# Row-packed correction matmuls for the logits and indexer scores, with query heads of the second attention processed in pairs

A Trainium2 kernel in Tile, reviewed for correctness before it was run.

## The reference

~~~python
import math
import jax, jax.numpy as jnp
from jax import lax
import numpy as np
D_MODEL = 1024
BATCH = 1
SEQ = 2048
DEPTH = 1
HEAD_DIM = 64
A_HEADS = 4
A_VDIM = 2 * HEAD_DIM
B_HEADS = 8
B_KV_HEADS = 2
B_GROUP = B_HEADS // B_KV_HEADS
IDX_HEADS = 8
IDX_DIM = 64
TOPK_MAX = 256
N_BUCKETS = 32
MAX_DISTANCE = 128
D_FF = 2816
CONV_W = 3
Q_BLOCK = 128
EPS = 1e-6
MIX_WIDTH = A_HEADS * A_VDIM + B_HEADS * HEAD_DIM
IN_SIZES = (A_HEADS * 2 * HEAD_DIM, A_HEADS * 2 * HEAD_DIM, A_HEADS * A_VDIM,
            B_HEADS * HEAD_DIM, B_KV_HEADS * HEAD_DIM, B_KV_HEADS * HEAD_DIM,
            IDX_HEADS * IDX_DIM, IDX_DIM, IDX_HEADS)
IN_COLS = sum(IN_SIZES)
kernel_name = 'hybrid_diffattn_dsa_convffn_block'
def rms_norm(x, g):
    xf = x.astype(jnp.float32)
    y = xf * lax.rsqrt(jnp.mean(xf * xf, axis=-1, keepdims=True) + EPS)
    return (y * g.astype(jnp.float32)).astype(x.dtype)
def t5_bucket(rel):
    n = jnp.maximum(rel, 0)
    max_exact = N_BUCKETS // 2
    nf = jnp.maximum(n, 1).astype(jnp.float32)
    large = max_exact + (jnp.log(nf / max_exact) / math.log(MAX_DISTANCE / max_exact)
                         * (N_BUCKETS - max_exact)).astype(jnp.int32)
    large = jnp.minimum(large, N_BUCKETS - 1)
    return jnp.where(n < max_exact, n, large)
def diff_attention(q, k, v, lam, lam_init, subln_g, bias_a):
    B_, S_, H, _, Dh = q.shape
    E = v.shape[-1]
    nb = S_ // Q_BLOCK
    kpos = jnp.arange(S_)
    scale = Dh ** -0.5
    def block(i):
        start = i * Q_BLOCK
        qb = lax.dynamic_slice_in_dim(q, start, Q_BLOCK, axis=1)
        qpos = start + jnp.arange(Q_BLOCK)
        rel = qpos[:, None] - kpos[None, :]
        bias = jnp.transpose(bias_a[t5_bucket(rel)], (2, 0, 1))
        logits = jnp.einsum('bthcd,bshcd->bhcts', qb, k).astype(jnp.float32) * scale
        logits = logits + bias[None, :, None].astype(jnp.float32)
        logits = jnp.where((rel >= 0)[None, None, None], logits, -jnp.inf)
        p = jax.nn.softmax(logits, axis=-1)
        attn = p[:, :, 0] - lam * p[:, :, 1]
        return jnp.einsum('bhts,bshe->bthe', attn.astype(v.dtype), v)
    out = lax.map(block, jnp.arange(nb))
    out = jnp.moveaxis(out, 0, 1).reshape(B_, S_, H, E)
    out = rms_norm(out, subln_g) * (1.0 - lam_init)
    return out.reshape(B_, S_, H * E)
def dsa_attention(q, k, v, iq, ik, iw, bias_b):
    B_, S_, HB, Dh = q.shape
    G = k.shape[2]
    R = HB // G
    topk = min(TOPK_MAX, S_ // 4)
    nb = S_ // Q_BLOCK
    kpos = jnp.arange(S_)
    scale = Dh ** -0.5
    def block(i):
        start = i * Q_BLOCK
        qb = lax.dynamic_slice_in_dim(q, start, Q_BLOCK, axis=1)
        iqb = lax.dynamic_slice_in_dim(iq, start, Q_BLOCK, axis=1)
        iwb = lax.dynamic_slice_in_dim(iw, start, Q_BLOCK, axis=1)
        qpos = start + jnp.arange(Q_BLOCK)
        causal = qpos[:, None] >= kpos[None, :]
        s_h = jax.nn.relu(jnp.einsum('bthd,bsd->bths', iqb, ik).astype(jnp.float32))
        score = jnp.einsum('bth,bths->bts', iwb.astype(jnp.float32), s_h)
        score = jnp.where(causal[None], score, -jnp.inf)
        _, idx = lax.top_k(score, topk)
        valid = idx <= qpos[None, :, None]
        kg = jax.vmap(lambda a, ix: a[ix])(k, idx)
        vg = jax.vmap(lambda a, ix: a[ix])(v, idx)
        qg = qb.reshape(B_, Q_BLOCK, G, R, Dh)
        logits = jnp.einsum('btgrd,btkgd->btgrk', qg, kg).astype(jnp.float32) * scale
        bias = bias_b[t5_bucket(qpos[None, :, None] - idx)]
        bias = jnp.transpose(bias.reshape(B_, Q_BLOCK, topk, G, R), (0, 1, 3, 4, 2))
        logits = jnp.where(valid[:, :, None, None, :], logits + bias.astype(jnp.float32), -jnp.inf)
        p = jax.nn.softmax(logits, axis=-1)
        o = jnp.einsum('btgrk,btkgd->btgrd', p.astype(vg.dtype), vg)
        return o.reshape(B_, Q_BLOCK, HB * Dh)
    out = lax.map(block, jnp.arange(nb))
    return jnp.moveaxis(out, 0, 1).reshape(B_, S_, HB * Dh)
def causal_dwconv(u, w, b):
    S_ = u.shape[1]
    up = jnp.pad(u, ((0, 0), (CONV_W - 1, 0), (0, 0)))
    y = b
    for j in range(CONV_W):
        y = y + up[:, j:j + S_] * w[j]
    return y
def setup_inputs(seed: int = 0) -> dict:
    key = jax.random.key(seed)
    ks = jax.random.split(key, 24)
    f32 = jnp.float32
    def nrm(k, shape, s):
        return jax.random.normal(k, shape, f32) * s
    L = DEPTH
    return {
        'x': nrm(ks[0], (BATCH, SEQ, D_MODEL), 1.0),
        'c': nrm(ks[1], (BATCH, D_MODEL), 1.0),
        'w_ada': nrm(ks[2], (L, D_MODEL, 6 * D_MODEL), 0.5 * D_MODEL ** -0.5),
        'b_ada': nrm(ks[3], (L, 6 * D_MODEL), 0.01),
        'g_attn': 1.0 + nrm(ks[4], (L, D_MODEL), 0.01),
        'w_in': nrm(ks[5], (L, D_MODEL, IN_COLS), D_MODEL ** -0.5),
        'q_norm_a': 1.0 + nrm(ks[6], (L, HEAD_DIM), 0.01),
        'k_norm_a': 1.0 + nrm(ks[7], (L, HEAD_DIM), 0.01),
        'q_norm_b': 1.0 + nrm(ks[8], (L, HEAD_DIM), 0.01),
        'k_norm_b': 1.0 + nrm(ks[9], (L, HEAD_DIM), 0.01),
        'lam_vecs': nrm(ks[10], (L, 4, HEAD_DIM), 0.1),
        'subln_a': 1.0 + nrm(ks[11], (L, A_VDIM), 0.01),
        'w_out': nrm(ks[12], (L, MIX_WIDTH, D_MODEL), MIX_WIDTH ** -0.5),
        'g_ffn': 1.0 + nrm(ks[13], (L, D_MODEL), 0.01),
        'w_up': nrm(ks[14], (L, D_MODEL, 2 * D_FF), D_MODEL ** -0.5),
        'conv_w': nrm(ks[15], (L, CONV_W, 2 * D_FF), CONV_W ** -0.5),
        'conv_b': nrm(ks[16], (L, 2 * D_FF), 0.01),
        'w_down': nrm(ks[17], (L, D_FF, D_MODEL), D_FF ** -0.5),
        'rel_bias': nrm(ks[18], (N_BUCKETS, A_HEADS + B_HEADS), 0.5),
    }
def reference(x, c, w_ada, b_ada, g_attn, w_in, q_norm_a, k_norm_a, q_norm_b, k_norm_b,
              lam_vecs, subln_a, w_out, g_ffn, w_up, conv_w, conv_b, w_down, rel_bias):
    B_, S_, _ = x.shape
    split_points = [int(v) for v in np.cumsum(IN_SIZES)[:-1]]
    bias_a = rel_bias[:, :A_HEADS]
    bias_b = rel_bias[:, A_HEADS:]
    for l in range(DEPTH):
        lam_init = 0.8 - 0.6 * math.exp(-0.3 * l)
        mod = jax.nn.silu(c) @ w_ada[l] + b_ada[l]
        sh_a, sc_a, gt_a, sh_f, sc_f, gt_f = jnp.split(mod, 6, axis=-1)
        h = rms_norm(x, g_attn[l]) * (1.0 + sc_a[:, None]) + sh_a[:, None]
        proj = h @ w_in[l]
        aq, ak, av, bq, bk, bv, iq, ik, iw = jnp.split(proj, split_points, axis=-1)
        aq = rms_norm(aq.reshape(B_, S_, A_HEADS, 2, HEAD_DIM), q_norm_a[l])
        ak = rms_norm(ak.reshape(B_, S_, A_HEADS, 2, HEAD_DIM), k_norm_a[l])
        av = av.reshape(B_, S_, A_HEADS, A_VDIM)
        bq = rms_norm(bq.reshape(B_, S_, B_HEADS, HEAD_DIM), q_norm_b[l])
        bk = rms_norm(bk.reshape(B_, S_, B_KV_HEADS, HEAD_DIM), k_norm_b[l])
        bv = bv.reshape(B_, S_, B_KV_HEADS, HEAD_DIM)
        iq = iq.reshape(B_, S_, IDX_HEADS, IDX_DIM)
        iw = iw * (IDX_HEADS * IDX_DIM) ** -0.5
        lv = lam_vecs[l].astype(jnp.float32)
        lam = jnp.exp(jnp.sum(lv[0] * lv[1])) - jnp.exp(jnp.sum(lv[2] * lv[3])) + lam_init
        o_a = diff_attention(aq, ak, av, lam, lam_init, subln_a[l], bias_a)
        o_b = dsa_attention(bq, bk, bv, iq, ik, iw, bias_b)
        mixed = jnp.concatenate([o_a, o_b], axis=-1) @ w_out[l]
        x = x + gt_a[:, None] * mixed
        h = rms_norm(x, g_ffn[l]) * (1.0 + sc_f[:, None]) + sh_f[:, None]
        u = causal_dwconv(h @ w_up[l], conv_w[l], conv_b[l])
        u_gate, u_val = jnp.split(u, 2, axis=-1)
        y = (jax.nn.silu(u_gate) * u_val) @ w_down[l]
        x = x + gt_f[:, None] * y
    return x
_drawn_inputs = setup_inputs
def setup_inputs(seed=0):
    import zlib
    import numpy as np
    out = dict(_drawn_inputs(seed))
    spreads = {}
    factors = {'b_ada': 4.817,
     'g_attn': 8.0,
     'q_norm_a': 8.0,
     'k_norm_a': 8.0,
     'q_norm_b': 8.0,
     'k_norm_b': 8.0,
     'lam_vecs': 6.337,
     'subln_a': 8.0,
     'g_ffn': 8.0,
     'conv_b': 8.0,
     'rel_bias': 3.213}
    for name, (base, spread) in spreads.items():
        noise = np.random.default_rng([zlib.crc32(name.encode()), seed]).standard_normal(out[name].shape)
        drawn = base * np.exp(spread * noise) if base else spread * noise
        out[name] = __import__('jax').numpy.asarray(drawn.astype(out[name].dtype))
    for name, factor in factors.items():
        out[name] = (out[name] * factor).astype(out[name].dtype)
    return out
~~~

## The kernel before

This version passed the check below.

Parts that the change does not touch are left out, as marked.

~~~python
import itertools
import math
from contextlib import ExitStack
import numpy as np
import concourse.bass as bass
import concourse.tile as tile
from concourse import mybir
from concourse._compat import with_exitstack
from concourse.masks import make_identity
F32 = mybir.dt.float32
F16 = mybir.dt.float16
BF16 = mybir.dt.bfloat16
I32 = mybir.dt.int32
AF = mybir.ActivationFunctionType
ALU = mybir.AluOpType
AX = mybir.AxisListType
PSUM = bass.MemoryType.PSUM
DRAM = bass.MemoryType.DRAM
P = 128
T = 2048
D = 1024
KD = D // P
TT = 512
NT = T // TT
NB = T // P
FF = 2816
NFC = FF // P
IN_COLS = 2888
TOPK = 256
EPS = 1e-6
NEG = -1e30
NEGS = -1e38
BIG = 2.0 ** 100
LAM0 = 0.8 - 0.6 * math.exp(-0.3 * 0)
EXPM = 0x7F800000
GROUPS = [
# ... lines 37 to 43 left out
FK = [1, 1, 1, 1.2, 1.2, 1]
E0 = dict(M=(0, .1), N=(.1, 1), I=(0, .5), A=(0, .4), B=(.4, .7), C=(.7, 1))
RESTN = 4 + 13 * 9 + 37 + 11 * 5
SMALL = 6
SHORT = 8
ORDER = [4, 5, 3, 0, 1, 2]
NE = 4
BUFS = dict(r2k=7, sq=2, wst=4, k4=4, big=4, ring=10, nb=5, q=4, qi=2, ki=2, hl=3, pT=3, f2k=8, g=12, wu=4, mask=2)
ATT0 = dict(big=6, ring=4, nb=5, q=4, ki=1, hl=3, pT=6)
R_REST = 0.75
R_FIRST = 0.4
RUNS = [(0, 2), (2, 2), (4, 4), (8, 4), (12, 2), (14, 2)]
IW = [None, None, (.5, 1.8), (2, 3), (3, 4), (4, 5)]
# ... lines 57 to 62 left out
def block_kernel(ctx: ExitStack, tc, x, c, w_ada, b_ada, g_attn, w_in, q_norm_a, k_norm_a, q_norm_b, k_norm_b,
# ... lines 64 to 66 left out
    V, S, G, PE = nc.vector, nc.scalar, nc.gpsimd, nc.tensor
    consts = ctx.enter_context(tc.tile_pool(name="consts", bufs=1))
    small = ctx.enter_context(tc.tile_pool(name="small", bufs=SMALL))
    dram = ctx.enter_context(tc.tile_pool(name="dram", bufs=1, space=DRAM))
    def mm_ps(name="mm", w=512):
        return psum.tile([P, 512], F32, name=name, tag="mm", bufs=PSB["mm"])[:, :w]
    def tp_ps(name="tp"):
        tag = "tp" if "tp" in PSB else "mm"
        return psum.tile([P, 512], F32, name=name, tag=tag, bufs=PSB[tag])
    idf = consts.tile([P, P], F32, name="idf")
    make_identity(nc, idf)
    ones_b = consts.tile([P, P], BF16, name="ones_b")
    V.memset(ones_b, 1.0)
    mhalf = consts.tile([P, 8], F32, name="mhalf")
    V.memset(mhalf, -0.5)
    def column(name, n=1):
        return consts.tile([P, n], F32, name=name)
    def stiny(name, n=1, dt=F32):
        return small.tile([P, n], dt, name=name)
# ... lines 86 to 89 left out
    def all_max(pool, out_, in_):
        m = pool.tile([P, P], F32, name="am_b", bufs=2)
# ... lines 92 to 135 left out
    convT = consts.tile([P, 4, 44], F32, name="convT")
    gvec = consts.tile([P, 64], F32, name="gvec")
    gaT, gfT, baT = gvec[:, 0:8], gvec[:, 8:16], gvec[:, 16:64]
    sc = column("sc", 8)
    ones = consts.tile([P, P], F32, name="ones")
    V.memset(ones, 1.0)
    def vec_setup(pool):
        rows = pool.tile([88, P], F32, name="rows", tag="rows", bufs=1)[0:72]
# ... lines 144 to 150 left out
        cT = pool.tile([P, 8], F32, name="cT")
        V.tensor_copy(cT, pt[:, 0:8])
        th = pool.tile([P, 8], F32, name="sc_th")
# ... lines 154 to 156 left out
    def conv_setup(pool):
        for half in range(2):
            crow = pool.tile([88, P], F32, name="crow", tag="rows", bufs=1)
# ... lines 160 to 167 left out
    modT = consts.tile([P, 48], F32, name="modT")
# ... lines 169 to 173 left out
    def hold(bi):
        tc.add_manual_dep(bi.ins, anchor0[bi.ins.engine].name,
                          mybir.DependencyInfo(mybir.DependencyClass.NoSync, mybir.DependencyReason.DATA), reason="order")
    pacing = False
    def pace(bi):
        if pacing and bi.ins.engine in anchor:
            tc.add_manual_dep(bi.ins, anchor[bi.ins.engine].name,
                              mybir.DependencyInfo(mybir.DependencyClass.NoSync, mybir.DependencyReason.DATA), reason="order")
    ada_last = {}
    def ada_load(pool, g, kk):
        if g < 2 and kk == 6:
            wt = ada_last[g]
        elif g < 2 and kk == 0:
            wt = pool.tile([P, 2, D], F32, name="wst", tag="wp", bufs=2)
        else:
            wt = pool.tile([P, 2, D], F32, name="wst", bufs=BUFS["wst"])
# ... lines 190 to 193 left out
    def ada(pool, g):
        acc = pool.tile([P, D], F32, name="ada_acc", tag={1: "wp", 2: "row", 5: "row"}.get(g, "acc"), bufs=2 if g == 1 else 1)
# ... lines 196 to 240 left out
    def w_load(pool, src):
        nk = src.shape[0] // P // 2
        tiles = []
        for i in range(2):
            tiles.append(pool.tile([P, nk, src.shape[1]], F32, name="wst", bufs=BUFS["wst"]))
            nc.sync.dma_start(tiles[i], src[i * nk * P:(i + 1) * nk * P].rearrange("(k p) n -> p k n", p=P))
        return tiles
    def scale_of(mx, s, inv):
        V.tensor_scalar(mx, mx, 1e-30, None, op0=ALU.max)
        e = stiny("prep_e", 1, I32)
# ... lines 251 to 254 left out
    def prep(pool, tiles, dst, w, inv, s_out=None, n2_out=None, done=None, held=False, gain=None):
        nk = tiles[0].shape[1]
        step = max(1, 1024 // w)
        pn = psum.tile([P, 512], F32, name="pn", tag="pn", bufs=2)
# ... lines 259 to 265 left out
        for n_, (i, k0, k1) in enumerate(pieces):
# ... lines 267 to 270 left out
            sq = pool.tile([P, step, w], BF16, name="prep_sq", tag="sq", bufs=BUFS["sq"])
# ... lines 272 to 314 left out
    def h_chunk(pool, xn, k, gp, sp, hT, c0, tag, bufs):
# ... lines 316 to 319 left out
        hf = pool.tile([P, TT], F32, name="h_f", tag=tag, bufs=bufs)
# ... lines 321 to 323 left out
        return a, b
    def acc3(ps, a, b, nk, k0=0, first=True, last=True):
        for k in range(k0, k0 + nk):
            PE.matmul(ps, a(0, k), b(0, k), start=(first and k == k0), stop=False)
            PE.matmul(ps, a(0, k), b(1, k), start=False, stop=False)
            PE.matmul(ps, a(1, k), b(0, k), start=False, stop=(last and k == k0 + nk - 1))
    def split(hi, lo, src, scale):
        S.activation(hi, src, AF.Copy, scale=scale)
        V.scalar_tensor_tensor(lo, src, scale, hi, op0=ALU.mult, op1=ALU.subtract)
    VS = 2.0 ** -14
    QS = 2.0 ** 12
    PB = 14
    inv_in = column("inv_in", 6)
    eps_in = column("eps_in", 6)
    def gain(pool, name, qg, kg):
        t = pool.tile([P, 2], F32, name=name + "_t")
# ... lines 340 to 354 left out
    ka_s = [dram.tile([P, 4, 4, 256], F16, name=f"ka_s{t}") for t in range(NT)]
    va_s = [dram.tile([P, 4, 4, 256], F16, name=f"va_s{t}") for t in range(NT)]
    kb_s = [dram.tile([P, 2, 4, 256], F16, name=f"kb_s{t}") for t in range(NT)]
    vb_s = [dram.tile([P, 2, 4, 128], F16, name=f"vb_s{t}") for t in range(NT)]
    ki_s = [dram.tile([P, 4, 256], F16, name=f"ki_s{t}") for t in range(NT)]
    qa_s = [dram.tile([P, 2048], F16, name=f"qa_s{b}") for b in range(NB)]
    qb_s = [dram.tile([P, 1024], F16, name=f"qb_s{b}") for b in range(NB)]
    qi_s = [dram.tile([P, 4, 1024], F16, name=f"qi_s{t}") for t in range(NT)]
    ot_s = [dram.tile([P, KD, 4, 2, P], F16, name=f"ot_s{t}") for t in range(NT)]
    iw_all = consts.tile([P, NB, 8], F32, name="iw_all")
    def width(g):
        return sum(n for _, n in GROUPS[g][1])
    def w_in_load(pool, g):
        tiles = [pool.tile([P, 4, 512], F32, name="win", bufs=2) for _ in range(2)]
# ... lines 369 to 384 left out
    def head_norm(pool, ps, g, nh, out_, rep=1):
        sq = pool.tile([P, 512], F32, name="hn_sq", tag="h_f", bufs=2)
# ... lines 387 to 399 left out
    def proj_unit(pool, t, g, b, wg, hT):
        name, w, blk = GROUPS[g][0], width(g), 4 * t + b
        d = {}
        def mm():
            ps = mm_ps(w=w)
            acc3(ps, lambda hl, k: hT[:, hl, k, b * P:(b + 1) * P], lambda hl, k: w_at(wg, hl, k, slice(0, w)), KD)
            if name == "av":
                va = pool.tile([P, 4, 2, P], F16, name="p_va", tag="r2k", bufs=BUFS["r2k"])
                split(va[:, :, 0, :], va[:, :, 1, :], ps.rearrange("p (h e) -> p h e", h=4), VS)
                nc.sync.dma_start(va_s[t][:, :, b], va.rearrange("p h l e -> p h (l e)"))
            elif name == "aq":
                d["qn"] = pool.tile([P, 8, 2, 64], F32, name="qn", tag="k4", bufs=BUFS["k4"])
                head_norm(pool, ps, g, 8, d["qn"], rep=2)
            elif name in ("ak", "bq"):
                d["qn"] = pool.tile([P, 8, 64], F32, name="kn", tag="kn", bufs=2)
                head_norm(pool, ps, g, 8, d["qn"])
            else:
                qn = d["qn"] = pool.tile([P, 3, 2, 64], F32, name="bn", tag="kn", bufs=2)
                V.tensor_copy(qn[:, 2], ps[:, None, 256:320].to_broadcast([P, 2, 64]))
                V.tensor_copy(iw_all[:, blk], ps[:, 320:328])
                if b == 0:
                    bt["v"] = pool.tile([P, 2, 4, 128], F16, name="p_vb", tag="r2k", bufs=BUFS["r2k"])
                    bt["k"] = pool.tile([P, 2, 4, 256], F16, name="p_kb", tag="k4", bufs=BUFS["k4"])
                    bt["i"] = pool.tile([P, 4, 256], F16, name="p_ki", tag="r2k", bufs=BUFS["r2k"])
# ... lines 424 to 430 left out
        def post():
            qn = d.get("qn")
            if name == "aq":
                for half in range(2):
                    qa = pool.tile([P, 4, 2, P], F16, name="p_qa", tag="r2k", bufs=BUFS["r2k"])
# ... lines 436 to 440 left out
            elif name in ("ak", "bq"):
# ... lines 442 to 444 left out
                kt = pool.tile([P, 4, 2, P], F16, name="p_kt", tag="r2k", bufs=BUFS["r2k"])
# ... lines 446 to 465 left out
    def iq_unit(pool, t, pr, wg, hT):
        def mm():
            ps = mm_ps()
            acc3(ps, lambda hl, k: w_at(wg, hl, k, slice(pr * P, (pr + 1) * P)), lambda hl, k: hT[:, hl, k, :], KD)
            qi = pool.tile([P, 4, 2, P], F16, name="p_qi", tag="r2k", bufs=BUFS["r2k"])
# ... lines 471 to 478 left out
    hT_s = {t: dram.tile([P, 2, KD, TT], F16, name=f"hT_s{t}") for t in (0, NT - 1)}
    def h_tile(pool, t, old=None):
        hTs.pop(old, None)
        hTs[t] = pool.tile([P, 2, KD, TT], F16, name="hT", bufs=3)
        if old is not None:
            nc.sync.dma_start(hTs[t], hT_s[t])
    def h_units(pool, t):
        h_tile(pool, t)
        for b0 in (0, 2):
            xt = []
            for b in range(4 * t + b0, 4 * t + b0 + 2):
                xt.append(pool.tile([P, D], F32, name="xt", tag="k4", bufs=BUFS["k4"]))
                nc.sync.dma_start(xt[-1], x2[b * P:(b + 1) * P])
            def norm():
                junk = pool.tile([P, D], BF16, name="junk", tag="kn", bufs=2)
# ... lines 494 to 511 left out
    def wg_tile(pool):
        return pool.tile([P, 2, KD, 512], F16, name="wg", bufs=2)
# ... lines 514 to 559 left out
    wo_s = dram.tile([P, 2, KD, 2, 512], F16, name="wo_s")
    wu_s = [dram.tile([P, 4, 2, KD, P], F16, name=f"wu_s{g}") for g in range(11)]
    wd_s = [dram.tile([P, NFC, 2, 512], F16, name=f"wd_s{h}") for h in range(2)]
    inv_wo, inv_wu, inv_wd = column("inv_wo", 2), column("inv_wu", 11), column("inv_wd", 11)
    n2_wu = column("n2_wu", 11)
    def prep_rest(pool, todo):
        def to_dram(tiles, shape, view, dram_of, w, **kw):
            out_ = {}
            def dst(i):
                if i not in out_:
                    out_[i] = pool.tile(shape, F16, name="wp", bufs=2)
# ... lines 571 to 584 left out
        def wd_load(g):
            t = pool.tile([P, 2, D], F32, name="wst", bufs=BUFS["wst"])
# ... lines 587 to 601 left out
    nbt_s = dram.tile([12, P, 2 * P], F32, name="nbt_s")
    nlam, gam, eps_o = column("nlam"), column("gam"), column("eps_o")
    sub_c, ob_c, o_inv = column("sub_c"), column("ob_c"), column("o_inv")
    cmask = consts.tile([P, P], F32, name="cmask")
    cws = consts.tile([P, 3, 44], F32, name="cws")
    sgh, isH = column("sgh"), column("isH")
    sgk, inv_y = column("sgk", 11), column("inv_y")
    halo = consts.tile([P, 44, 2], F32, name="halo")
    def attn_biases(pool):
        V.memset(cmask, 0.0)
        G.affine_select(cmask, cmask, pattern=[[-1, P]], compare_op=ALU.is_ge, fill=NEGS, base=0, channel_multiplier=1)
        W = 384
        tmp = pool.tile([32, 3, W], F32, name="b_tmp", tag="wst", bufs=BUFS["wst"])
        rel, bk, rv = tmp[:, 0], tmp[:, 1], tmp[:12, 2]
        G.iota(rel, pattern=[[-1, W]], base=255, channel_multiplier=0, allow_small_or_imprecise_dtypes=True)
        pidx = pool.tile([32, 1], F32, name="b_pidx")
# ... lines 618 to 622 left out
        rb = pool.tile([32, 12], F32, name="b_rb")
        r31 = pool.tile([32, 12], F32, name="b_r31")
# ... lines 625 to 627 left out
        skew = dram.tile([12, P, W], F32, name="skew")
        pm = tp_ps("pb")[:12, :W]
        PE.matmul(pm, rb, bk, start=True, stop=True)
        up = pool.tile([12, 3], F32, name="b_up")
# ... lines 632 to 639 left out
        rvd = dram.tile([12, W], F32, name="rvd")
# ... lines 641 to 644 left out
    def attn_scales(pool, scratch):
# ... lines 646 to 669 left out
        sl = pool.tile([P, 1], F32, name="subl")
# ... lines 671 to 676 left out
        pow2_floor(mo[:, 1:2], mo[:, 0:1])
        up = stiny("mo_up")
        pow2_inv(up, mo[:, 1:2], 14)
        pow2_inv(o_inv, up, 0)
        V.tensor_scalar(sub_c, sl, 1.0 - LAM0, None, op0=ALU.mult)
        V.tensor_scalar(sub_c, sub_c, up, None, op0=ALU.mult)
        V.tensor_scalar(ob_c, iv[:, 1:2], up, 2.0 ** -PB, op0=ALU.mult, op1=ALU.mult)
    def ffn_setup(pool, scratch):
        V.memset(halo, 0.0)
# ... lines 686 to 692 left out
        for g in range(11):
            gs = slice(4 * g, 4 * g + 4)
            V.tensor_scalar(cws[:, :, gs], convT[:, 0:3, gs], inv_wu[:, g:g + 1], isH, op0=ALU.mult, op1=ALU.mult)
            V.tensor_copy(nrm[:, gs], root[:, g:g + 1].to_broadcast([P, 4]))
# ... lines 697 to 704 left out
        V.tensor_tensor(nrm[:, 0:22], nrm[:, 0:22], nrm[:, 22:44], op=ALU.mult)
        m = stiny("f_m", 2)
        V.tensor_reduce(m[:, 0:1], nrm[:, 0:22], op=ALU.max, axis=AX.X)
        all_max(pool, m[:, 1:2], m[:, 0:1])
# ... lines 709 to 711 left out
    def ffn_scales():
        t = stiny("f_t")
        m = stiny("f_m")
        V.tensor_reduce(m, inv_wd, op=ALU.max, axis=AX.X)
        pow2_inv(t, m, 0)
        V.tensor_scalar(sgk, inv_wd, sgh, t, op0=ALU.mult, op1=ALU.mult)
        pow2_inv(t, sgh, -1)
        V.tensor_scalar(inv_y, m, t, None, op0=ALU.mult)
    def chunks(n):
        out_, c0 = [], 0
        while c0 < n:
            out_.append((c0, min(n, c0 + 512)))
            c0 += 512
        return out_
    def s_ps(w, tag="s"):
        return psum.tile([P, 512], F32, name=tag, tag=tag, bufs=PSB[tag])[:, :w]
    part = {}
    def big(n):
        w = 512 if n <= 512 else 1024 if n <= 1024 else T
        at = part["at"] if part.get("w") == w else XW
        if at == XW:
            part.update(w=w, at=0, tile=X.tile([P, XW], F32, name="big", tag="big", bufs=BUFS["big"]))
# ... lines 734 to 736 left out
    def ring(name, src, w=256):
        r = X.tile([P, 4, 256], F16, name=name, tag="ring", bufs=BUFS["ring"])
        nc.sync.dma_start(r[:, :, :w], src)
        return r
    def nb_tile(name="nb"):
        return X.tile([P, 2 * P], F32, name=name, tag="nb", bufs=BUFS["nb"])
    def q_tile(name, src, tag="q"):
        q = X.tile([P, 8 if tag == "qi" else 4, P], F16, name=name, tag=tag, bufs=BUFS[tag])
        n = src.shape[1] // P
        nc.sync.dma_start(q[:, 0:n].rearrange("p h q -> p (h q)"), src)
        return q
    def logits(ps, l, c0, c1, n, near, far, mx, nm):
        f = min(c1, max(c0, n - 256))
        for a0, a1 in ((c0, f), (f, c1)):
            if a1 <= a0:
                continue
            src, acc = ps[:, a0 - c0:a1 - c0], mx[:, nm:nm + 1]
            if a0 >= n - 256:
                V.tensor_tensor_reduce(l[:, a0:a1], src, near[:, 256 - (n - a0):256 - (n - a1)], 1.0, -3e38,
                                       op0=ALU.add, op1=ALU.max, accum_out=acc)
            elif far is None:
                V.tensor_scalar(l[:, a0:a1], src, 1.0, None, op0=ALU.mult, op1=ALU.max, accum_out=acc)
            else:
                V.tensor_tensor_reduce(l[:, a0:a1], src, far[:, a0:a1], 1.0, -3e38, op0=ALU.add, op1=ALU.max,
                                       accum_out=acc)
            nm += 1
        return nm
    def weights_t(d, i, src, scale):
        d["pT"] = []
        nb_ = min(XW // P, 8)
        for b0 in range(0, i + 1, nb_):
            b1 = min(b0 + nb_, i + 1)
            w = (b1 - b0) * P
            hl = X.tile([P, 2 * nb_ * P], F16, name="hl", bufs=BUFS["hl"])
            split(hl[:, :w], hl[:, w:2 * w], src[:, b0 * P:b1 * P], scale)
            pp = X.tile([P, 2 * nb_, P], F16, name="pT", bufs=BUFS["pT"])
            nc.sync.dma_start(pp[:, :2 * (b1 - b0)], hl[:, :2 * w], transpose=True)
            d["pT"].append((pp, b0, b1))
            yield (b1 - b0) * 0.15
    def weights_v(d, pv):
        for t_ in d["pT"]:
            pv(*t_)
            yield 0.1
    def a_units(b0, nb_):
        t = b0 // 4
        for h in range(4):
            ks = [ring("ka", ka_s[tt][:, h]) for tt in range(t + 1)]
            vs = [ring("va", va_s[tt][:, h]) for tt in range(t + 1)]
            nb = nb_tile()
            nc.sync.dma_start(nb, nbt_s[h])
            for i in range(b0, b0 + nb_):
                if i % 2 == 0:
                    os_ = X.tile([P, 2, P], F32, name="oas", bufs=2)
                yield a_unit(t, h, i, i - 1 if i % 2 else None, ks, vs, nb, os_[:, i % 2], os_)
    def a_unit(t, h, i, first, ks, vs, nb, out_, os_):
        n = (i + 1) * P
        d = {}
        def s1():
            qt = q_tile("qa", qa_s[i][:, h * 512:(h + 1) * 512])
            d["L"], d["sum"] = [], stiny("a_sum", 2)
            for cc in range(2):
                l = big(n)
                d["L"].append(l)
                mx = stiny("a_mx", 5)
                nm = 0
                for c0, c1 in chunks(n):
                    ps = s_ps(c1 - c0)
                    rhs = ks[c0 // 512][:, 0:(c1 - c0) // P, cc * P:(cc + 1) * P]
                    PE.matmul(ps, qt[:, 2 * cc], rhs, start=True, stop=False)
                    PE.matmul(ps, qt[:, 2 * cc + 1], rhs, start=False, stop=True)
                    nm = logits(ps, l, c0, c1, n, nb, None, mx, nm)
                    yield (c1 - c0) / 960 + 0.15
                m = stiny("a_m")
                V.tensor_scalar(mx[:, :nm], mx[:, :nm], ga_neg, None, op0=ALU.mult, op1=ALU.min, accum_out=m)
                S.activation(l[:, :n], l[:, :n], AF.Exp, scale=ga_inv, bias=m, accum_out=d["sum"][:, cc:cc + 1])
        def s2():
            L, ssum = d["L"], d["sum"]
            bt = stiny("a_bt")
            V.reciprocal(bt, ssum[:, 1:2])
            V.tensor_scalar(bt, bt, ssum[:, 0:1], nlam, op0=ALU.mult, op1=ALU.mult)
            for c0 in range(0, n, 1024):
                c1 = min(n, c0 + 1024)
                V.scalar_tensor_tensor(L[0][:, c0:c1], L[1][:, c0:c1], bt, L[0][:, c0:c1], op0=ALU.mult, op1=ALU.add)
            yield n / 960
            yield from weights_t(d, i, L[0], gam)
        def s3():
            ssum = d["sum"]
            po = s_ps(512, "o")
            def pv(pp, b0, b1):
                for j in range(b0, b1):
                    v = vs[j // 4][:, j % 4]
                    hi, lo = pp[:, j - b0], pp[:, b1 - 2 * b0 + j]
                    PE.matmul(po[:, 0:256], hi, v, start=(j == 0), stop=False)
                    PE.matmul(po[:, 0:128], lo, v[:, 0:128], start=False, stop=(j == i))
            yield from weights_v(d, pv)
            o = X.tile([P, 2, P], F32, name="oa", bufs=2)
            S.activation(o[:, 1], po[:, 128:256], AF.Copy)
            V.tensor_tensor(o[:, 0], po[:, 0:128], o[:, 1], op=ALU.add)
            ss = stiny("a_ss", 4)
            S.activation(o[:, 1], o[:, 0], AF.Square, accum_out=ss[:, 0:1])
            V.tensor_scalar(ss[:, 1:2], ssum[:, 0:1], ssum[:, 0:1], eps_o, op0=ALU.mult, op1=ALU.mult)
            V.scalar_tensor_tensor(ss[:, 2:3], ss[:, 0:1], 1.0 / 128, ss[:, 1:2], op0=ALU.mult, op1=ALU.add)
            G.tensor_tensor(ss[:, 3:4], ss[:, 2:3], mhalf[:, 0:1], op=ALU.pow)
            V.tensor_scalar(out_, o[:, 0], ss[:, 3:4], None, op0=ALU.mult)
        def s4():
            n_ = i - first + 1
            pt = s_ps(n_ * P)
            for j in range(n_):
                PE.transpose(pt[:, j * P:(j + 1) * P], os_[:, j], idf)
            ot = X.tile([P, 2, 2, P], F16, name="ota", bufs=1)
            pt = pt.rearrange("p (b q) -> p b q", q=P)
            split(ot[:, :, 0], ot[:, :, 1], pt, sub_c)
            nc.sync.dma_start(ot_s[t][:, h, first % 4:first % 4 + n_], ot)
            yield 0.5
        return [s1(), s2(), s3()] if first is None else [s1(), s2(), s3(), s4()]
    mask_s = {i: dram.tile([P, (i + 1) * P], BF16, name=f"mask_s{i}") for i in range(2, NB)}
    def att_i(b0, nb_):
        t = b0 // 4
        for b1 in range(max(b0, 2), b0 + nb_, 2):
            blks = [b1, b1 + 1]
            scs, mks, qis = [], [], []
            for i in blks:
                scs.append(X.tile([P, XW], F32, name="sc", bufs=2))
                mks.append(X.tile([P, XW], BF16, name="mask", bufs=2))
                qis.append(q_tile("qi", qi_s[i // 4][:, i % 4], "qi"))
            rl = X.tile([P, 2, 512], F32, name="relu", tag="junk", bufs=1)
            nr = 0
            for c in range(t + 1):
                ki = X.tile([P, 4, 256], F16, name="ki", bufs=BUFS["ki"])
                nc.sync.dma_start(ki, ki_s[c])
                for j, i in enumerate(blks):
                    n = (i + 1) * P
                    sc_, qi = scs[j], qis[j]
                    c0, c1 = c * 512, min(c * 512 + 512, n)
                    if c1 <= c0:
                        continue
                    kk = ki[:, 0:(c1 - c0) // P]
                    for h in range(8):
                        ps = s_ps(c1 - c0, "si")
                        PE.matmul(ps, qi[:, h], kk[:, :, 0:P], start=True, stop=False)
                        PE.matmul(ps, qi[:, h], kk[:, :, P:2 * P], start=False, stop=True)
                        w = iw_all[:, i, h:h + 1]
                        if h == 0:
                            V.tensor_scalar(sc_[:, c0:c1], ps, 0.0, w, op0=ALU.max, op1=ALU.mult)
                        else:
                            nr += 1
                            r = rl[:, nr % 2, :c1 - c0]
                            S.activation(r, ps, AF.Relu)
                            V.scalar_tensor_tensor(sc_[:, c0:c1], r, w, sc_[:, c0:c1], op0=ALU.mult,
                                                   op1=ALU.add)
                        yield (c1 - c0) / 960 + 0.1
                    if c1 == n:
                        V.tensor_tensor(sc_[:, n - P:n], sc_[:, n - P:n], cmask, op=ALU.add)
                    V.tensor_copy(mks[j][:, c0:c1], sc_.bitcast(BF16).rearrange("p (n t) -> p n t", t=2)[:, c0:c1, 1])
            st = X.tile([P, 4, 2], I32, name="sel", bufs=2)
            K, M, C, FL = st[:, 0], st[:, 1], st[:, 2], st[:, 3]
            cf = X.tile([P, 4, 2], F32, name="self", bufs=2)
            cnt, thr, tf, fl = cf[:, 0], cf[:, 1], cf[:, 2], cf[:, 3]
            ns = [(i + 1) * P for i in blks]
            junk = X.tile([P, XW], BF16, name="cjunk", tag="junk", bufs=1)
# ... lines 897 to 900 left out
            def count(j, op, src):
                V.tensor_scalar(junk[:, :ns[j]], src[j][:, :ns[j]], C[:, j:j + 1].bitcast(F32), None, op0=op,
                                op1=ALU.add, accum_out=cnt[:, j:j + 1])
            def flip(j=0, j1=2):
                V.tensor_scalar(M[:, j:j1], M[:, j:j1], -2 ** 31, None, op0=ALU.bitwise_xor)
# ... lines 906 to 910 left out
            for bit in range(30, -1, -1):
                for j in range(2):
                    if j == 0 and (bit > 15 or b0 < SHORT):
                        count(j, ALU.is_ge, mks if bit > 15 else scs)
                    else:
                        S.activation(junk[:, :ns[j]], scs[j][:, :ns[j]], AF.Sign, bias=C[:, j:j + 1].bitcast(F32),
                                     accum_out=cnt[:, j:j + 1])
                V.tensor_tensor(FL, cnt, thr, op=ALU.is_ge)
                V.scalar_tensor_tensor(K, FL, bit, K, op0=ALU.logical_shift_left, op1=ALU.bitwise_or)
# ... lines 920 to 939 left out
            for j, i in enumerate(blks):
                n = ns[j]
                th_, mk = Cf[:, j:j + 1], mks[j]
                cs = X.tile([P, XW], F16, name="cs", tag="junk", bufs=1)
# ... lines 944 to 950 left out
    def b_units(b0, nb_):
        t = b0 // 4
        for g in range(2):
            ks = [ring("kb", kb_s[tt][:, g]) for tt in range(t + 1)]
            vs = [ring("vb", vb_s[tt][:, g], 128) for tt in range(t + 1)]
            nbs = []
            for r in range(4):
                nbs.append(nb_tile())
                nc.sync.dma_start(nbs[r], nbt_s[4 + 4 * g + r])
            for i in range(b0, b0 + nb_):
                st = {}
                for r in range(4):
                    yield b_unit(t, g, i % 4, r, ks, vs, nbs[r], st)
    def b_pairs(b0, nb_):
        for p0 in range(b0, b0 + nb_, 2):
            yield from pipeline(b_units(p0, 2))
            yield None
    def b_unit(t, g, b, r, ks, vs, nb, st):
        i = 4 * t + b
        n = (i + 1) * P
        d = {}
        def s1():
            if r == 0:
                st["q"] = q_tile("qb", qb_s[i][:, g * 512:(g + 1) * 512])
                st["o"] = X.tile([P, 4, 64], F32, name="ob", bufs=2)
                if i >= 2:
                    st["m"] = X.tile([P, XW], BF16, name="mask_in", bufs=BUFS["mask"])
                    nc.sync.dma_start(st["m"][:, :n], mask_s[i])
            near = nb
            if i >= 2:
                near = nb_tile("nbm")
                G.tensor_tensor(near, nb, st["m"][:, n - 256:n], op=ALU.add)
            l = d["l"] = big(n)
            mx = stiny("b_mx", 5)
            nm = 0
            for c0, c1 in chunks(n):
                ps = s_ps(c1 - c0)
                kk = ks[c0 // 512][:, 0:(c1 - c0) // P]
                PE.matmul(ps, st["q"][:, r], kk[:, :, 0:P], start=True, stop=False)
                PE.matmul(ps, st["q"][:, r], kk[:, :, P:2 * P], start=False, stop=True)
                nm = logits(ps, l, c0, c1, n, near, st.get("m"), mx, nm)
                yield (c1 - c0) / 960 + 0.15
            m = d["m"] = stiny("b_m", 3)
            V.tensor_scalar(mx[:, :nm], mx[:, :nm], gb_neg, None, op0=ALU.mult, op1=ALU.min, accum_out=m[:, 0:1])
            S.activation(l[:, :n], l[:, :n], AF.Exp, scale=gb_inv, bias=m[:, 0:1], accum_out=m[:, 1:2])
        def s2():
            yield from weights_t(d, i, d["l"], 2.0 ** PB)
        def s3():
            m = d["m"]
            V.reciprocal(m[:, 2:3], m[:, 1:2])
            po = s_ps(512, "o")
            def pv(pp, b0, b1):
                for j in range(b0, b1):
                    v = vs[j // 4][:, j % 4]
                    hi, lo = pp[:, j - b0], pp[:, b1 - 2 * b0 + j]
                    PE.matmul(po[:, 0:128], hi, v[:, 0:128], start=(j == 0), stop=False)
                    PE.matmul(po[:, 0:64], lo, v[:, 0:64], start=False, stop=(j == i))
            yield from weights_v(d, pv)
            tmp = X.tile([P, 64], F32, name="obt", bufs=2)
            S.activation(tmp, po[:, 64:128], AF.Copy, scale=m[:, 2:3])
            V.scalar_tensor_tensor(st["o"][:, r], po[:, 0:64], m[:, 2:3], tmp, op0=ALU.mult, op1=ALU.add)
        def s4():
            pt = s_ps(512)
            for j in range(2):
                PE.transpose(pt[:, j * P:(j + 1) * P], st["o"][:, 2 * j:2 * j + 2].rearrange("p r e -> p (r e)"), idf)
            ot = X.tile([P, 2, 2, P], F16, name="otb", bufs=2)
            split(ot[:, :, 0], ot[:, :, 1], pt[:, 0:256].rearrange("p (k q) -> p k q", k=2), ob_c)
            nc.sync.dma_start(ot_s[t][:, 4 + 2 * g:6 + 2 * g, b].rearrange("p k l q -> p k (l q)"),
                              ot.rearrange("p k l q -> p k (l q)"))
            yield 0.5
        return [s1(), s2(), s3(), s4()] if r == 3 else [s1(), s2(), s3()]
    x1_s = [[dram.tile([TT, D], F32, name=f"x1_s{t}_{v}") for v in range(2)] for t in range(NT)]
    def f2k(name, w=TT):
        return Z.tile([P, TT + 2], F32, name=name, tag="f2k", bufs=BUFS["f2k"])[:, :w]
    def g_tile(name, shape, dt=F16):
        return Z.tile(shape, dt, name=name, tag="g", bufs=BUFS["g"])
    def out_proj(bs, nb_, hT):
        ots = []
        t = bs // 4
        for k in range(KD):
            o = g_tile("ot", [P, 4, 2, P])
            ots.append(o)
        for b0 in range(0, nb_, 2):
            if b0:
# ... lines 1035 to 1038 left out
            for half in range(2):
                hs = slice(half * 512, half * 512 + 512)
                ps = [mm_ps(), mm_ps()]
                for k0 in range(0, KD, 2):
                    wo = Z.tile([P, 2, 2, 512], F16, name="wo", tag="wu", bufs=BUFS["wu"])
# ... lines 1044 to 1048 left out
                for j in range(2):
                    rows = slice((bs % 4 + b0 + j) * P, (bs % 4 + b0 + j + 1) * P)
                    xt = f2k("xt3")
                    nc.sync.dma_start(xt, x2[(bs + b0 + j) * P:(bs + b0 + j + 1) * P, hs])
                    x_ = x1[j, half] = f2k("x1")
                    V.scalar_tensor_tensor(x_, ps[j], inv_wo[:, half:half + 1], xt, op0=ALU.mult, op1=ALU.add)
                    nc.sync.dma_start(x1_s[t][0][rows, hs], x_)
            ss = stiny("h2_ss", 8)
            junk = f2k("junk2").bitcast(BF16)[:, 0:512]
            for j in range(2):
                for half in range(2):
                    S.activation(junk, x1[j, half], AF.Square, accum_out=ss[:, 2 * j + half:2 * j + half + 1])
            V.tensor_tensor(ss[:, 4:6], ss[:, 0:4:2], ss[:, 1:4:2], op=ALU.add)
            V.tensor_scalar(ss[:, 4:6], ss[:, 4:6], 1.0 / D, EPS, op0=ALU.mult, op1=ALU.add)
# ... lines 1063 to 1067 left out
            for k in range(KD):
                pt = tp_ps()
                for j in range(2):
                    PE.transpose(pt[:, j * P:(j + 1) * P], x1[j, k // 4][:, (k % 4) * P:(k % 4 + 1) * P], idf)
                hf = f2k("hf3", 256)
                S.activation(hf, pt[:, :256], AF.Identity, scale=gpf[:, k:k + 1], bias=spf[:, k:k + 1])
                cs = slice(b0 * P, b0 * P + 256)
                V.tensor_copy(hT[:, 0, k, cs], hf)
                V.tensor_tensor(hT[:, 1, k, cs], hf, hT[:, 0, k, cs], op=ALU.subtract)
                yield 0.3
    def ffn(b0, nb_):
        t, n = b0 // 4, nb_ * P
        rows = slice(b0 % 4 * P, b0 % 4 * P + n)
        hT = Z.tile([P, 2, KD, TT], F16, name="h2T", bufs=1)
        yield from out_proj(b0, nb_, hT)
        for hf_ in range(2):
            g = []
            for c_ in range(11 * hf_, 11 * hf_ + 11):
                ab = []
                for q in range(2):
                    cc = c_ + 22 * q
                    wu = Z.tile([P, 2, KD, P], F16, name="wu", tag="wu", bufs=BUFS["wu"])
                    nc.sync.dma_start(wu, wu_s[cc // 4][:, cc % 4])
                    ps = mm_ps(w=n)
                    acc3(ps, lambda hl, k: wu[:, hl, k], lambda hl, k: hT[:, hl, k, :n], KD)
                    ut = f2k("ut", n + 2)
                    G.tensor_copy(ut[:, 0:2], halo[:, cc])
                    S.activation(ut[:, 2:], ps, AF.Copy)
                    a = f2k("ua", n)
                    S.activation(a, ps, AF.Identity, scale=cws[:, 2, cc:cc + 1], bias=convT[:, 3, cc:cc + 1])
                    V.scalar_tensor_tensor(a, ut[:, 1:n + 1], cws[:, 1, cc:cc + 1], a, op0=ALU.mult, op1=ALU.add)
                    u0 = f2k("u0", n)
                    G.tensor_scalar(u0, ut[:, 0:n], cws[:, 0, cc:cc + 1], None, op0=ALU.mult)
                    G.tensor_tensor(a, a, u0, op=ALU.add)
                    G.tensor_copy(halo[:, cc], ut[:, n:n + 2])
                    ab.append(a)
                    yield 5.1 * nb_ / 4
                th_ = f2k("uth", n)
                S.activation(th_, ab[0], AF.Tanh, scale=0.5)
                V.scalar_tensor_tensor(ab[0], th_, 1.0, ab[0], op0=ALU.add, op1=ALU.mult)
                G.tensor_tensor(ab[0], ab[0], ab[1], op=ALU.mult)
                gt = g_tile("gT", [P, 2, TT])
                split(gt[:, 0, :n], gt[:, 1, :n], ab[0], sgk[:, c_ // 2:c_ // 2 + 1])
                g.append(gt)
            for j0 in range(0, nb_, 2):
                for half in range(2):
                    hs = slice(half * 512, half * 512 + 512)
                    ps, xd = [mm_ps(), mm_ps()], []
                    for j in range(2):
                        xd.append(f2k("xd"))
                        rows = slice((b0 % 4 + j0 + j) * P, (b0 % 4 + j0 + j + 1) * P)
                        nc.sync.dma_start(xd[j], x1_s[t][hf_][rows, hs])
                    for k0 in range(0, 11, 2):
                        k1 = min(11, k0 + 2)
                        wd = Z.tile([P, 2, 2, 512], F16, name="wd", tag="wu", bufs=BUFS["wu"])
                        nc.sync.dma_start(wd[:, :k1 - k0], wd_s[half][:, 11 * hf_ + k0:11 * hf_ + k1])
                        for j in range(2):
                            cs = slice((j0 + j) * P, (j0 + j + 1) * P)
                            acc3(ps[j], lambda hl, k: g[k][:, hl, cs], lambda hl, k: wd[:, k - k0, hl], k1 - k0, k0, k0 == 0,
                                 k1 == 11)
                        yield 1.28 * (k1 - k0)
                    for j in range(2):
                        rows = slice((b0 % 4 + j0 + j) * P, (b0 % 4 + j0 + j + 1) * P)
                        V.scalar_tensor_tensor(xd[j], ps[j], inv_y, xd[j], op0=ALU.mult, op1=ALU.add)
                        dst = out2[(b0 + j0 + j) * P:(b0 + j0 + j + 1) * P, hs] if hf_ else x1_s[t][1][rows, hs]
                        nc.sync.dma_start(dst, xd[j])
    def timeline(parts):
        live = {n_: [g_, float(w_), 0.0, t0, t1, after] for n_, (g_, w_, t0, t1, after) in parts.items()}
        def due(n_):
            p_ = live[n_]
            return p_[3] + (p_[4] - p_[3]) * min(1.0, p_[2] / max(1, p_[1]))
        while live:
            n_ = min(live, key=due)
            while True:
                first = [m_ for m_ in live[n_][5] if m_ in live]
                if not first:
# ... lines 1144 to 1149 left out
    def fill():
        nonlocal Z
        with tc.tile_pool(name="ffn", bufs=1) as Z:
# ... lines 1153 to 1164 left out
    Z = None
    PSB = dict(mm=3, tp=3, pn=2)
    with tc.tile_pool(name="early", bufs=1) as pool:
        with tc.tile_pool(name="psum1", bufs=1, space=PSUM) as psum, tc.tile_pool(name="early2", bufs=1) as pool2:
# ... lines 1169 to 1172 left out
            t_ = pool.tile([P, 2, 2, D], F32, name="wg", bufs=2)
# ... lines 1174 to 1182 left out
            def late():
# ... lines 1184 to 1187 left out
                scratch = pool2.tile([P, D], F32, name="scratch", tag="acc", bufs=1)
# ... lines 1189 to 1215 left out
        PSB = dict(mm=2, tp=1, s=2, si=2, o=1)
        bufs = dict(BUFS)
        BUFS.update(ATT0)
        XW = 512
        with tc.tile_pool(name="psum1b", bufs=1, space=PSUM) as psum, tc.tile_pool(name="att0", bufs=1) as X:
            ci, ca, cb = work[0]
            bg = b_pairs(*RUNS[0])
            timeline(dict(M=(pipeline(until_none(fu)), 20, *E0["M"], ()),
                          N=(pipeline(fu), 132, *E0["N"], ("M",)),
# ... lines 1225 to 1229 left out
    PSB = dict(mm=2, s=3, si=2, o=1)
    XW = T
    part.clear()
    with tc.tile_pool(name="psum2", bufs=1, space=PSUM) as psum, tc.tile_pool(name="att", bufs=1) as X:
# ... lines 1234 to 1261 left out
_INS = ['x', 'c', 'w_ada', 'b_ada', 'g_attn', 'w_in', 'q_norm_a', 'k_norm_a', 'q_norm_b', 'k_norm_b', 'lam_vecs',
        'subln_a', 'w_out', 'g_ffn', 'w_up', 'conv_w', 'conv_b', 'w_down', 'rel_bias']
def kernel(**inputs):
# ... lines 1265 to 1269 left out
    for name in _INS:
        a = np.ascontiguousarray(inputs[name])
        arrays[f"in_{name}_dram"] = a
        args.append(nc.dram_tensor(f"in_{name}_dram", a.shape, mybir.dt.from_np(a.dtype), kind="ExternalInput").ap())
    args.append(nc.dram_tensor("out_0_dram", (1, T, D), F32, kind="ExternalOutput").ap())
# ... lines 1275 to 1279 left out
~~~

## The change

Each logit is built from a full 128-row fp16 matmul plus a correction matmul on the low halves. Half of that correction multiplies low by low and is negligible. The change keeps only the useful 64 rows, using rows 0-63 for one head or component and rows 64-127 for its partner, so that two corrections can share the PE array. To have partners side by side, `a_unit` handles both components per chunk, `att_i` takes indexer heads two at a time, and `b_unit` now covers two query heads.

~~~diff
--- before.py
+++ after.py
@@ -793,20 +793,25 @@
         d = {}
         def s1():
             qt = q_tile("qa", qa_s[i][:, h * 512:(h + 1) * 512])
             d["L"], d["sum"] = [], stiny("a_sum", 2)
+            mxs, nms = [], [0, 0]
             for cc in range(2):
-                l = big(n)
-                d["L"].append(l)
-                mx = stiny("a_mx", 5)
-                nm = 0
-                for c0, c1 in chunks(n):
-                    ps = s_ps(c1 - c0)
-                    rhs = ks[c0 // 512][:, 0:(c1 - c0) // P, cc * P:(cc + 1) * P]
-                    PE.matmul(ps, qt[:, 2 * cc], rhs, start=True, stop=False)
-                    PE.matmul(ps, qt[:, 2 * cc + 1], rhs, start=False, stop=True)
-                    nm = logits(ps, l, c0, c1, n, nb, None, mx, nm)
+                d["L"].append(big(n))
+                mxs.append(stiny("a_mx", 5))
+            for c0, c1 in chunks(n):
+                pss = [s_ps(c1 - c0), s_ps(c1 - c0)]
+                kc = ks[c0 // 512][:, 0:(c1 - c0) // P]
+                for cc in range(2):
+                    PE.matmul(pss[cc], qt[:, 2 * cc], kc[:, :, cc * P:(cc + 1) * P], start=True, stop=False)
+                for cc in range(2):
+                    rs = slice(64 * cc, 64 * cc + 64)
+                    PE.matmul(pss[cc], qt[rs, 2 * cc + 1], kc[rs, :, cc * P:(cc + 1) * P], start=False, stop=True)
+                for cc in range(2):
+                    nms[cc] = logits(pss[cc], d["L"][cc], c0, c1, n, nb, None, mxs[cc], nms[cc])
                     yield (c1 - c0) / 960 + 0.15
+            for cc in range(2):
+                l, mx, nm = d["L"][cc], mxs[cc], nms[cc]
                 m = stiny("a_m")
                 V.tensor_scalar(mx[:, :nm], mx[:, :nm], ga_neg, None, op0=ALU.mult, op1=ALU.min, accum_out=m)
                 S.activation(l[:, :n], l[:, :n], AF.Exp, scale=ga_inv, bias=m, accum_out=d["sum"][:, cc:cc + 1])
         def s2():
@@ -870,12 +875,18 @@
                     c0, c1 = c * 512, min(c * 512 + 512, n)
                     if c1 <= c0:
                         continue
                     kk = ki[:, 0:(c1 - c0) // P]
+                    pss = []
                     for h in range(8):
-                        ps = s_ps(c1 - c0, "si")
-                        PE.matmul(ps, qi[:, h], kk[:, :, 0:P], start=True, stop=False)
-                        PE.matmul(ps, qi[:, h], kk[:, :, P:2 * P], start=False, stop=True)
+                        if h % 2 == 0:
+                            pss = [s_ps(c1 - c0, "si"), s_ps(c1 - c0, "si")]
+                            for e in range(2):
+                                PE.matmul(pss[e], qi[:, h + e], kk[:, :, 0:P], start=True, stop=False)
+                            for e in range(2):
+                                rs = slice(64 * e, 64 * e + 64)
+                                PE.matmul(pss[e], qi[rs, h + e], kk[rs, :, P:2 * P], start=False, stop=True)
+                        ps = pss[h % 2]
                         w = iw_all[:, i, h:h + 1]
                         if h == 0:
                             V.tensor_scalar(sc_[:, c0:c1], ps, 0.0, w, op0=ALU.max, op1=ALU.mult)
                         else:
@@ -958,58 +969,69 @@
                 nbs.append(nb_tile())
                 nc.sync.dma_start(nbs[r], nbt_s[4 + 4 * g + r])
             for i in range(b0, b0 + nb_):
                 st = {}
-                for r in range(4):
-                    yield b_unit(t, g, i % 4, r, ks, vs, nbs[r], st)
+                for r in range(0, 4, 2):
+                    yield b_unit(t, g, i % 4, r, ks, vs, nbs[r:r + 2], st)
     def b_pairs(b0, nb_):
         for p0 in range(b0, b0 + nb_, 2):
             yield from pipeline(b_units(p0, 2))
             yield None
-    def b_unit(t, g, b, r, ks, vs, nb, st):
+    def b_unit(t, g, b, r0, ks, vs, nbs, st):
         i = 4 * t + b
         n = (i + 1) * P
-        d = {}
+        d = [{}, {}]
         def s1():
-            if r == 0:
+            if r0 == 0:
                 st["q"] = q_tile("qb", qb_s[i][:, g * 512:(g + 1) * 512])
                 st["o"] = X.tile([P, 4, 64], F32, name="ob", bufs=2)
                 if i >= 2:
                     st["m"] = X.tile([P, XW], BF16, name="mask_in", bufs=BUFS["mask"])
                     nc.sync.dma_start(st["m"][:, :n], mask_s[i])
-            near = nb
-            if i >= 2:
-                near = nb_tile("nbm")
-                G.tensor_tensor(near, nb, st["m"][:, n - 256:n], op=ALU.add)
-            l = d["l"] = big(n)
-            mx = stiny("b_mx", 5)
-            nm = 0
+            nears, mxs, nms = [], [], [0, 0]
+            for e in range(2):
+                near = nbs[e]
+                if i >= 2:
+                    near = nb_tile("nbm")
+                    G.tensor_tensor(near, nbs[e], st["m"][:, n - 256:n], op=ALU.add)
+                nears.append(near)
+                d[e]["l"] = big(n)
+                mxs.append(stiny("b_mx", 5))
             for c0, c1 in chunks(n):
-                ps = s_ps(c1 - c0)
+                pss = [s_ps(c1 - c0), s_ps(c1 - c0)]
                 kk = ks[c0 // 512][:, 0:(c1 - c0) // P]
-                PE.matmul(ps, st["q"][:, r], kk[:, :, 0:P], start=True, stop=False)
-                PE.matmul(ps, st["q"][:, r], kk[:, :, P:2 * P], start=False, stop=True)
-                nm = logits(ps, l, c0, c1, n, near, st.get("m"), mx, nm)
-                yield (c1 - c0) / 960 + 0.15
-            m = d["m"] = stiny("b_m", 3)
-            V.tensor_scalar(mx[:, :nm], mx[:, :nm], gb_neg, None, op0=ALU.mult, op1=ALU.min, accum_out=m[:, 0:1])
-            S.activation(l[:, :n], l[:, :n], AF.Exp, scale=gb_inv, bias=m[:, 0:1], accum_out=m[:, 1:2])
+                for e in range(2):
+                    PE.matmul(pss[e], st["q"][:, r0 + e], kk[:, :, 0:P], start=True, stop=False)
+                for e in range(2):
+                    rs = slice(64 * e, 64 * e + 64)
+                    PE.matmul(pss[e], st["q"][rs, r0 + e], kk[rs, :, P:2 * P], start=False, stop=True)
+                for e in range(2):
+                    nms[e] = logits(pss[e], d[e]["l"], c0, c1, n, nears[e], st.get("m"), mxs[e], nms[e])
+                    yield (c1 - c0) / 960 + 0.15
+            for e in range(2):
+                m = d[e]["m"] = stiny("b_m", 3)
+                V.tensor_scalar(mxs[e][:, :nms[e]], mxs[e][:, :nms[e]], gb_neg, None, op0=ALU.mult, op1=ALU.min,
+                                accum_out=m[:, 0:1])
+                S.activation(d[e]["l"][:, :n], d[e]["l"][:, :n], AF.Exp, scale=gb_inv, bias=m[:, 0:1],
+                             accum_out=m[:, 1:2])
         def s2():
-            yield from weights_t(d, i, d["l"], 2.0 ** PB)
+            for e in range(2):
+                yield from weights_t(d[e], i, d[e]["l"], 2.0 ** PB)
         def s3():
-            m = d["m"]
-            V.reciprocal(m[:, 2:3], m[:, 1:2])
-            po = s_ps(512, "o")
-            def pv(pp, b0, b1):
-                for j in range(b0, b1):
-                    v = vs[j // 4][:, j % 4]
-                    hi, lo = pp[:, j - b0], pp[:, b1 - 2 * b0 + j]
-                    PE.matmul(po[:, 0:128], hi, v[:, 0:128], start=(j == 0), stop=False)
-                    PE.matmul(po[:, 0:64], lo, v[:, 0:64], start=False, stop=(j == i))
-            yield from weights_v(d, pv)
-            tmp = X.tile([P, 64], F32, name="obt", bufs=2)
-            S.activation(tmp, po[:, 64:128], AF.Copy, scale=m[:, 2:3])
-            V.scalar_tensor_tensor(st["o"][:, r], po[:, 0:64], m[:, 2:3], tmp, op0=ALU.mult, op1=ALU.add)
+            for e in range(2):
+                m = d[e]["m"]
+                V.reciprocal(m[:, 2:3], m[:, 1:2])
+                po = s_ps(512, "o")
+                def pv(pp, b0, b1):
+                    for j in range(b0, b1):
+                        v = vs[j // 4][:, j % 4]
+                        hi, lo = pp[:, j - b0], pp[:, b1 - 2 * b0 + j]
+                        PE.matmul(po[:, 0:128], hi, v[:, 0:128], start=(j == 0), stop=False)
+                        PE.matmul(po[:, 0:64], lo, v[:, 0:64], start=False, stop=(j == i))
+                yield from weights_v(d[e], pv)
+                tmp = X.tile([P, 64], F32, name="obt", bufs=2)
+                S.activation(tmp, po[:, 64:128], AF.Copy, scale=m[:, 2:3])
+                V.scalar_tensor_tensor(st["o"][:, r0 + e], po[:, 0:64], m[:, 2:3], tmp, op0=ALU.mult, op1=ALU.add)
         def s4():
             pt = s_ps(512)
             for j in range(2):
                 PE.transpose(pt[:, j * P:(j + 1) * P], st["o"][:, 2 * j:2 * j + 2].rearrange("p r e -> p (r e)"), idf)
@@ -1017,9 +1039,9 @@
             split(ot[:, :, 0], ot[:, :, 1], pt[:, 0:256].rearrange("p (k q) -> p k q", k=2), ob_c)
             nc.sync.dma_start(ot_s[t][:, 4 + 2 * g:6 + 2 * g, b].rearrange("p k l q -> p k (l q)"),
                               ot.rearrange("p k l q -> p k (l q)"))
             yield 0.5
-        return [s1(), s2(), s3(), s4()] if r == 3 else [s1(), s2(), s3()]
+        return [s1(), s2(), s3(), s4()] if r0 == 2 else [s1(), s2(), s3()]
     x1_s = [[dram.tile([TT, D], F32, name=f"x1_s{t}_{v}") for v in range(2)] for t in range(NT)]
     def f2k(name, w=TT):
         return Z.tile([P, TT + 2], F32, name=name, tag="f2k", bufs=BUFS["f2k"])[:, :w]
     def g_tile(name, shape, dt=F16):
~~~

## The check

The check is the build for the chip, then a run in the instruction-level simulator with its race detector on. The run must end, and the outputs must be finite and agree with the reference within bounds. The ways it can end:

A. it passes
B. a data race: two accesses to the same memory (SBUF, PSUM or DRAM) that nothing orders, a PSUM bank conflict among them
C. a semaphore race: a wait that different increments can meet, or an increment or clear that is not ordered with a wait and can change what the wait sees
D. deadlock or hang: instructions wait on each other for ever, whether the build finds the cycle, the simulator stops, or the run times out
E. NaN or inf turns up in an output or on the way
F. wrong values: finite, but they differ from the reference by more than the check allows
G. a read of memory that was never written or still holds another tile's data, or an access out of bounds
H. the build refuses the kernel: no space, an operand or instruction that the hardware rules do not allow, or a check of the builder such as low-precision accumulation
I. the chip stops the program with an error

## The review, before the run

**Row halves (numerics).** This is the place that deserves the least trust, because the producers' row placement lies in lines left out.
- `PE.matmul(pss[e], st["q"][rs, r0 + e], kk[rs, :, P:2 * P], ...)` is right only if the high half of head `r0+e` sits in rows `64*e`.
- `ak` and `bq` share one path into `kt [P, 4, 2, P]`, built from a transpose of two stacked 64-wide heads. `p_qi` has the same shape and also comes from two stacked heads. Leaving the high half in its own lanes gives exactly rows `64*e`, with the low half in the other rows. The three new slices use that one parity rule.
- The other operand suits either order. `aq` is normed with `rep=2`, giving [q;q]. The `bn` tile duplicates k, giving [kh;kh] and [kl;kl].
- If the high half were always in rows 0-63, odd heads would lose qh·kl, about 2^-12 relative. That would show as wrong values.
- With the expected layout only lo·lo is lost, about 2^-24 relative.

**Operands.** Stationary and moving operands both start at partition 0 or 64 with 64 rows, which is a legal row tile. Partners write different PSUM tiles, hence different banks. The 128-row matmul with `start=True` sets the written bits on all output rows before the 64-row one accumulates.

**PSUM.** Tags and bank totals are unchanged: 2+1+2+2+1 = 8 in the first phase and 2+3+2+1 = 8 later. `si` has two slots and one pair in use. `s` has 2 or 3 slots; a pair plus the `pt` of `s4` only queues, since each reader is independent of later `s` tiles, apart from the `nb` case below. `o` has one slot; in `s3` the second head's `po` is written after the first is evacuated.

**`nb`, five slots.** The four `nbs` stay at least through the group's first block, and now two `nbm` tiles are wanted: six against five.
- While all four `nbs` are held, `nears[1]` must wait until `nears[0]` is released. That needs only the `e=0` logits, which never read `nears[1]`.
- The hard case is n mod 512 = 128 (i = 4, 8, 12), where the near window spans two chunks. There `pss[1]` of the first chunk waits for `nears[1]`, while `nears[0]` still has a read in the second chunk.
- With `s=3`, the second chunk's `pss[0]` takes the slot freed by the first chunk's `pss[0]`. Its logits run ahead, `nears[0]` is freed and the chain resolves. It serialises without forming a cycle.
- In the first phase (i < 2) no `nbm` tile exists, so `s=2` is safe there.

**`pT` and `hl`, three slots.** For i ≥ 8, `s2` writes 2 heads × 2 batches = 4 `pT` tiles before its `s3`. The fourth waits for the first, which is freed by the `e=0` matmuls in `s3`. Those, with the evacuation after them, need `po`, `vs` and `m`, not the fourth tile. No cycle.

**`big`, four slots.** Two buffers per B unit, with one unit in `s1` and one in `s2`, make four. That is the same load `a_unit` already had. Release needs only the splits in `s2`.

**Small tiles.** `b_m` has 2 tiles × 3 stages = 6 live, equal to `SMALL`. `b_mx` and `a_mx` have two per unit. `mx` still needs at most 5 columns, and only the first `nms[e]` are read.

**Other lifetimes.** `ob` has two slots: block i+1 is first written in the step where block i is transposed, so two suffice. The mask tile is read only in the two `s1` stages of its block. `ring` and `q` are used as before.

**Indices.** `nbs[r:r + 2]` matches `r0 + e`. `s4` is attached at `r0 == 2`, after all four columns of `st["o"]` are written. `pv` is used up inside its own loop trip, so the closure over `po` is sound. `d[e]` is passed to `weights_t` and `weights_v` consistently.

**Races.** In the changed code all ordering of accesses is generated from tile accesses. No manual semaphore is added.

Chances: A 0.77, B 0.02, C 0.01, D 0.09, E 0.01, F 0.06, G 0.01, H 0.02, I 0.01.
Forecast: A

## The result

The version passed the check. It also gave the right result on a Trainium2 chip.

## Which parts matter

Each of these was run through the same check:

- the change without its part at lines 797 to 809 (from `for cc in range(2):`) of the kernel before: passed the check
- the change without its part at lines 874 to 877 (from `for h in range(8):`) of the kernel before: passed the check

## Why

**Row halves.** In `b_unit` the full matmul against `kk[:, :, 0:P]` uses all 128 rows. The correction `PE.matmul(pss[e], st["q"][rs, r0 + e], kk[rs, :, P:2 * P], start=False, stop=True)` uses the 64 rows at `64 * e`. Only the low-by-low product is dropped if the high half of the stacked operand lies in those rows.

In `b_unit` and `att_i` the stacked operand is the query, and the kept term is q-high times k-low. In `a_unit` it is the key, and the kept term is q-low times k-high. The lines that fill `p_kt` and `p_qi` are left out, so the layout is inferred from tile shapes, `rep=2` and the duplicated `bn` tile. The outputs agreed with the reference in the simulator and were right on a chip, which fits that layout. The bounds are not shown, so the pass does not measure how much a wrong half would cost (not run). One slip would be `rs` fixed at rows 0 to 63 for both partners.

**Accumulation.** Each `pss[e]` is opened by a `start=True` matmul that writes the same columns and all its output rows before the 64-row matmul adds. Partners come from separate `s_ps` calls. Each tile has 512 fp32 columns, a whole bank, so the two partners' row tiles do not share one. Packing both partners into one tile would lose that separation (not run).

**Two `nbm` tiles.** A group keeps four `nbs`, so the five slots leave at most one for `nears` while all four are held. In code order both `G.tensor_tensor(near, nbs[e], ...)` writes come first and the `logits` calls follow. With one slot left, the second write waits for the last read of `nears[0]`, which comes later in the code.

That last read is `logits` for `e=0`, and it reads only `pss[0]` and `nears[0]`. At i = 4, 8 and 12 it falls in the last chunk, after `logits` for `e=1` of the chunk before. The later `e=0` work therefore has to be scheduled ahead of a stalled `e=1` call, and nothing it needs depends on that call. A fifth resident bias, or a single `s` slot, would remove this way out (not run).

**`pT`.** For i ≥ 8, `s2` makes two batches for each of two heads, four tiles against the `pT=3` of `BUFS` (the lines that would put it back after `ATT0` are left out). In code order the fourth write precedes the `s3` matmuls that free the first tile. Those matmuls do not read the fourth tile, so they can go first. The build finds slot deadlocks, and it found none.

**Maxima.** Each head has its own `nms[e]` and `mxs[e]`. The count reaches five columns at most, as at n = 1664: one, one, two and one. One counter shared by both heads would leave unwritten columns inside `mx[:, :nm]`.

**Tail.** `s4` is attached `if r0 == 2`, after all four columns of `st["o"]` are written. Keeping the old test against 3 would have left `s4` out and parts of `ot_s` unwritten (not run).

**Parts left out.** The version without the `a_unit` part passed, and so did the version without the `att_i` part. Neither part is needed to make the rest correct. The `b_unit` part was present in every run of the changed kernel shown, so its removal alone is not run.

**Not settled.** `pipeline` and most of the scheduling around it are left out. How often the tight slots stall, and whether the change saves time, is not shown.

## On a chip

The Trainium skill's page "PSUM — Partial Sum Buffer" says that different row tiles may not access one PSUM bank at the same time; by the code, each partner's `s_ps` tile fills its own bank. The result states that the chip gave the right values, so what stays open is speed: no timing is shown, and the overlap of the two 64-row matmuls is not measured.

## The review in hindsight

The forecast was right. The deciding step was following each oversubscribed tag to the instruction that frees it: "That needs only the `e=0` logits, which never read `nears[1]`", and for `pT` that the freeing matmuls do not need the fourth tile. Both counts exceed the slots, so stopping at the count would have suggested a deadlock.

Three points were weaker. The `pT` argument says the matmuls and the evacuation after them "need `po`, `vs` and `m`" and ends with "No cycle", but it does not ask who else may hold the single `o` slot. `a_unit` uses the tags `o`, `pT` and `hl` too. Had the two kinds of unit been interleaved, an `a_unit` holding or first in line for `o` while waiting for a `pT` slot could have closed a cycle. The interleaving is in lines left out, and the build shows only that no such cycle formed.

The sentence that odd heads "would lose qh·kl" holds for `b_unit` and `att_i`. In `a_unit` the second matmul uses the low query half `qt[rs, 2 * cc + 1]`, so the term at risk there is q-low times k-high.

The second chunk's `pss[0]` need not take "the slot freed by the first chunk's `pss[0]`": with `s=3` the third slot may be free already. The conclusion stands either way.

## What to carry to other kernels

When work is regrouped into pairs, recount every shared tag per pair. Where the count exceeds the slots, find the instruction that frees one of the held tiles and check that nothing it needs depends on the waiting tile; here five `nb` slots for six tiles and three `pT` slots for four passed. When a matmul is cut to a row half, write out which product each half carries for each caller, and keep the outputs of two row tiles that may run at the same time in different PSUM banks, as the Trainium skill's page "PSUM — Partial Sum Buffer" requires.
